# A change to a kernel

A Trainium2 kernel in raw Bass. Each change is traced through the code before it is run; then its result is given, and at the end why.

## The inputs

From the reference program:

~~~python
D_MODEL = 2048
BATCH = 1
SEQ = 256
DEPTH = 2
HEAD_DIM = 128
N_SB_HEADS = D_MODEL // (2 * HEAD_DIM)
N_FOX_HEADS = D_MODEL // (2 * HEAD_DIM)
SB_WIDTH = N_SB_HEADS * HEAD_DIM
FOX_WIDTH = N_FOX_HEADS * HEAD_DIM
IN_WIDTH = 3 * SB_WIDTH + 3 * FOX_WIDTH + N_FOX_HEADS
N_MLA_HEADS = 16
Q_LORA_RANK = 512
KV_LORA_RANK = 512
QK_NOPE_DIM = 128
QK_ROPE_DIM = 64
QK_HEAD_DIM = QK_NOPE_DIM + QK_ROPE_DIM
V_HEAD_DIM = 128
DOWN_WIDTH = Q_LORA_RANK + KV_LORA_RANK + QK_ROPE_DIM
D_FF = 4 * D_MODEL
BLOCK_Q = 128
ROPE_THETA = 10000.0
EPS = 1e-6
FORGET_BIAS_CENTER = 3.0
N_EVEN = (DEPTH + 1) // 2
N_ODD = DEPTH // 2
kernel_name = "hybrid_stickbreak_fox_mla_sqrelu"
_drawn_inputs = setup_inputs
def setup_inputs(seed: int = 0) -> dict:
    key = jax.random.key(seed)
    ks = jax.random.split(key, 24)
    def dense(k, shape, fan_in):
        return jax.random.normal(k, shape, jnp.float32) * (fan_in ** -0.5)
    def gain(k, shape):
        return 1.0 + 0.02 * jax.random.normal(k, shape, jnp.float32)
    x = jax.random.normal(ks[0], (BATCH, SEQ, D_MODEL), jnp.float32)
    offsets = jax.random.randint(ks[1], (BATCH, 1), 0, 2048, dtype=jnp.int32)
    positions = offsets + jnp.arange(SEQ, dtype=jnp.int32)[None, :]
    return {
        "x": x,
        "positions": positions,
        "ln_mix_g": gain(ks[2], (DEPTH, D_MODEL)),
        "ln_mlp_g": gain(ks[3], (DEPTH, D_MODEL)),
        "sf_w_in": dense(ks[4], (N_EVEN, D_MODEL, IN_WIDTH), D_MODEL),
        "sf_b_f": FORGET_BIAS_CENTER + 0.1 * jax.random.normal(ks[5], (N_EVEN, N_FOX_HEADS), jnp.float32),
        "fox_q_g": gain(ks[6], (N_EVEN, HEAD_DIM)),
        "fox_k_g": gain(ks[7], (N_EVEN, HEAD_DIM)),
        "sf_w_o": dense(ks[8], (N_EVEN, SB_WIDTH + FOX_WIDTH, D_MODEL), SB_WIDTH + FOX_WIDTH),
        "mla_w_down": dense(ks[9], (N_ODD, D_MODEL, DOWN_WIDTH), D_MODEL),
        "mla_q_a_g": gain(ks[10], (N_ODD, Q_LORA_RANK)),
        "mla_kv_a_g": gain(ks[11], (N_ODD, KV_LORA_RANK)),
        "mla_w_uq": dense(ks[12], (N_ODD, Q_LORA_RANK, N_MLA_HEADS * QK_HEAD_DIM), Q_LORA_RANK),
        "mla_w_ukv": dense(ks[13], (N_ODD, KV_LORA_RANK, N_MLA_HEADS * (QK_NOPE_DIM + V_HEAD_DIM)), KV_LORA_RANK),
        "mla_q_g": gain(ks[14], (N_ODD, QK_HEAD_DIM)),
        "mla_k_g": gain(ks[15], (N_ODD, QK_HEAD_DIM)),
        "mla_w_o": dense(ks[16], (N_ODD, N_MLA_HEADS * V_HEAD_DIM, D_MODEL), N_MLA_HEADS * V_HEAD_DIM),
        "mlp_w_up": dense(ks[17], (DEPTH, D_MODEL, D_FF), D_MODEL),
        "mlp_w_down": dense(ks[18], (DEPTH, D_FF, D_MODEL), D_FF),
    }
def setup_inputs(seed=0):
    import zlib
    import numpy as np
    out = dict(_drawn_inputs(seed))
    spreads = {}
    factors = {'ln_mix_g': 3.981,
     'sf_b_f': 40.848,
     'fox_q_g': 8.0,
     'fox_k_g': 8.0,
     'mla_q_a_g': 8.0,
     'mla_kv_a_g': 8.0,
     'mla_q_g': 8.0,
     'mla_k_g': 8.0}
    for name, (base, spread) in spreads.items():
        noise = np.random.default_rng([zlib.crc32(name.encode()), seed]).standard_normal(out[name].shape)
        drawn = base * np.exp(spread * noise) if base else spread * noise
        out[name] = __import__('jax').numpy.asarray(drawn.astype(out[name].dtype))
    for name, factor in factors.items():
        out[name] = (out[name] * factor).astype(out[name].dtype)
    return out
~~~

## The kernel

This version passes the check below. Parts that the changes do not touch are left out, as marked.

~~~python
from contextlib import ExitStack
import math
import numpy as np
import concourse.bass as bass
from concourse import mybir
F32 = mybir.dt.float32
F32R = mybir.dt.float32r
I32 = mybir.dt.int32
ALU = mybir.AluOpType
ACT = mybir.ActivationFunctionType
AX_X = mybir.AxisListType.X
P = 128
T = 256
TT = T // P
D = 2048
KT = D // P
HD = 128
NHG = 8
D_FF = 8192
NB = D_FF // D
RANK = 512
NOPE, ROPE = 128, 64
HALF = ROPE // 2
QKD = NOPE + ROPE
EPS = 1e-6
THETA = 10000.0
NEG = -1e30
SB_SCALE = HD ** -0.5
MLA_SCALE = QKD ** -0.5
N = 512
AHEAD = 4
SLOTS = 4
GROUPS = 4
def plan_chunks():
    def full(matrix, col, width=N, k_tiles=KT):
        return [(matrix, 4, 4 * P * l, col, width) for l in range(k_tiles // 4)]
# ... lines 37 to 54 left out
MLP_PIECES = NB * 64
# ... lines 56 to 59 left out
P_END = P_MLP1 + MLP_PIECES
def pieces_of(chunks, start):
    out, n = {}, start
    for _, _, loads in chunks:
        for _, kts, _, _, width in loads:
            out[n] = out[n + 1] = (kts // 2, width)
            n += 2
    return out
SHAPES = {**pieces_of(MIX0, P_MIX0), **pieces_of(MIX1, P_MIX1)}
def shape_of(n):
    return SHAPES.get(n, (2, N))
def chunk_starts(chunks, start):
    out, n = {}, start
    for name, _, loads in chunks:
        out[name] = n
        n += 2 * len(loads)
    return out
# ... lines 77 to 81 left out
DOWN_BANK = (4, 6, 0, 2)
GAIN_COL = (0, 32, 16, 48)
NORM_ADDED = (0, ADDED_WO0, ADDED_MLP0 + 4 * (NB - 1), ADDED_WO1)
def rows_bank(no):
    return 2 * ((no if no < len(ROWS0) else no - len(ROWS0)) % 2)
def out_bank(c):
    return 2 * ((c + 1) % 2)
def up_set(c):
    return (c + 1) % 2
def plan_steps():
    plan = {}
    def at(n, *steps):
        plan.setdefault(n, []).extend(steps)
    base = [AT0[f"q{g}"] for g in range(GROUPS)]
    for g in range(GROUPS):
        for e in range(4 if g else 0):
            h = 4 * (g - 1) + e
            for what, j in (("scores", 0), ("probs", 2), ("out", 4)):
                at(base[g] + 6 * e + j, (what, h))
        at(base[g] + 12, ("turn", 4 * g))
        at(base[g] + 14, ("turn", 4 * g + 1))
        at(base[g] + 20, ("turn", 4 * g + 2))
        at(base[g] + 22, ("turn", 4 * g + 3))
    o = AT0["o0"]
    for e in range(4):
        at(o + e + 2, ("probs", 12 + e))
    for e in range(4):
        at(min(o + e + 3, o + 5), ("out", 12 + e))
    for e in range(4):
        at(o + e, ("scores", 12 + e))
    at(2, ("square_x", 0))
    at(4, ("square_x", 1))
    at(5, ("first_r", 0))
    at(6, ("gains", 0))
    at(9, ("angles", 0))
    at(11, ("sines", 0))
    for o in (AT0["o0"], AT1["o0"]):
        for c in range(3):
            at(o + 8 * (c + 1) + 2, ("turn_x", c))
    at(AT1["ckv"] + 2, ("turn_x", 3))
    at(AT1["ckv"] + 4, ("norm_rows", 0))
    at(AT1["cq"] + 3, ("turn_c", 0))
    at(AT1["cq"] + 5, ("turn_c", 1))
    at(AT1["ukv0"], ("turn_c", 2), ("turn_c", 3))
    for g in range(8):
        b = [AT1[f"ukv{g + i}"] if g + i < 8 else AT1["o0"] for i in range(2)]
        k, q, ropes = (16 + 3 * g + i for i in range(3))
        if g < 7:
            at(b[1] + 1, ("turn", k))
            at(b[1] + 2, ("turn", q))
            at(b[1] + 3, ("turn", ropes))
    for g in range(6):
        b = [AT1[f"ukv{g + i}"] if g + i < 8 else AT1["o0"] + 4 * (g + i - 8) for i in range(4)]
        h = 16 + 2 * g
        at(b[2] + 1, ("scores", h))
        at(b[2] + 2, ("scores", h + 1))
        at(b[2] + 3, ("probs", h))
        at(b[3], ("out", h), ("probs", h + 1))
        at(b[3] + 1, ("out", h + 1))
    o = AT1["o0"]
    at(o, ("scores", 28), ("turn", 37))
    at(o + 1, ("turn", 38), ("scores", 29))
    at(o + 2, ("turn", 39), ("probs", 28))
    at(o + 3, ("out", 28), ("probs", 29), ("scores", 30))
    at(o + 4, ("out", 29), ("probs", 30), ("scores", 31))
    at(o + 5, ("probs", 31), ("out", 30), ("out", 31))
    for at_, chunks in ((AT0, MIX0), (AT1, MIX1)):
        for name, kind, loads in chunks:
            if kind == "rows":
                at(at_[name] + 2 * len(loads) - 1, ("rows", name))
            elif kind == "narrow":
                at(at_[name] + 1, ("narrow", name))
                at(at_[name] + 2, ("rows", name))
    for n in (AT0["o0"] - 1, AT0["o0"] + 5, AT1["o0"] - 1, AT1["o0"] + 5):
        at(n, ("split", 0))
    plan[AT1["o0"] - 1].sort(key=lambda step: ("turn", "rows", "probs", "split").index(step[0]))
    for n in [*range(P_MIX0, P_MLP0), *range(P_MIX1, P_MLP1)]:
        if not any(what == "split" for what, _ in plan.get(n, [])):
            plan.setdefault(n, []).insert(0, ("split", 0))
    return plan
STEPS = plan_steps()
def steps_after(n):
    return STEPS.get(n, [])
def build(nc, x, positions, ln_mix_g, ln_mlp_g, sf_w_in, sf_b_f, fox_q_g, fox_k_g, sf_w_o,
          mla_w_down, mla_q_a_g, mla_kv_a_g, mla_w_uq, mla_w_ukv, mla_q_g, mla_k_g, mla_w_o,
          mlp_w_up, mlp_w_down, out):
    matrices = {"w_in": sf_w_in[0], "w_o": sf_w_o[0], "w_down": mla_w_down[0], "w_ukv": mla_w_ukv[0],
                "w_uq": mla_w_uq[0], "mla_w_o": mla_w_o[0]}
    with ExitStack() as ctx:
        def sb(name, shape, dt=F32):
            return ctx.enter_context(nc.sbuf_tensor(name, shape, dt))
        def sem(name):
            return ctx.enter_context(nc.semaphore(name))
        x_tok = sb("x_tok", [P, TT, D])
        h = sb("h", [P, KT, 2, T], F32R)
        a = sb("a", [P, KT, 2, T], F32R)
        raw = sb("raw", [P, SLOTS, 4 * N])
        halves = sb("halves", [P, SLOTS, 2, 2 * N], F32R)
        nat = sb("nat", [P, 2, TT, N])
        mix = sb("mix", [P, 8192])
        heads = sb("heads", [P, 7, 3 * P])
        side = sb("side", [P, 4, P])
        ident = sb("ident", [P, P])
        ones = sb("ones", [P, P])
        tri_ge = sb("tri_ge", [P, P])
        tri_le = sb("tri_le", [P, P])
        ones_gt = sb("ones_gt", [P, 2 * P])
        sb_mask = sb("sb_mask", [P, 3 * P])
        sm_mask = sb("sm_mask", [P, 3 * P])
        gains = sb("gains", [P, 76])
        q_gain = sb("q_gain", [P, 2])
        rope_g = sb("rope_g", [P, 2, ROPE])
        b_f = sb("b_f", [P, NHG])
        fl = sb("fl", [P, 3, TT, NHG])
        log_f = sb("log_f", [P, TT, NHG])
        pos_i = sb("pos_i", [P, TT], I32)
        pos_f = sb("pos_f", [P, TT])
        inv_freq = sb("inv_freq", [P, HALF])
        rope_c = sb("rope_c", [P, 2, TT, ROPE])
        rope_s = sb("rope_s", [P, 2, TT, ROPE])
        kpe_ss = sb("kpe_ss", [P, TT])
        st = sb("st", [P, 4, 8])
        ss_x = sb("ss_x", [P, TT])
        ss_c = sb("ss_c", [P, TT, 4])
        r2_tok = sb("r2_tok", [P, TT])
        r_tok = sb("r_tok", [P, TT])
        mx = sb("mx", [P, 2, 2])
        nmx = sb("nmx", [P, 2, 2])
        row_sum = sb("row_sum", [P, 2, 2])
        row_inv = sb("row_inv", [P, 2, 2])
        qT = mix[:, 0:2048].rearrange("p (b h t) -> p b h t", b=2, h=4)
        kT = mix[:, 2048:4096].rearrange("p (b h t) -> p b h t", b=2, h=4)
        v_tok = mix[:, 4096:6144].rearrange("p (b s n) -> p b s n", b=2, s=TT)
        qT1 = mix[:, 0:1024].rearrange("p (b h t) -> p b h t", b=2, h=2)
        kT1 = mix[:, 1024:2048].rearrange("p (b h t) -> p b h t", b=2, h=2)
        rT1 = mix[:, 2048:3072].rearrange("p (b w t) -> p b w t", b=2, w=2)
        kv_tok = mix[:, 3072:6144].rearrange("p (b s h w n) -> p b s h w n", b=3, s=TT, h=2, w=2)
        q_tok = mix[:, 6144:6912].rearrange("p (s h n) -> p s h n", s=TT, h=2)
        k_tok = mix[:, 6912:7424].rearrange("p (s h n) -> p s h n", s=TT, h=2)
        q_rot = mix[:, 7424:7936].rearrange("p (w s h n) -> p w s h n", w=2, s=TT, h=2)
        k_rot = mix[:, 7936:8192].rearrange("p (s h n) -> p s h n", s=TT, h=2)
        o_buf = nat[:, 1, :, T:2 * T]
        narrow_t = nat[:, 0, 0]
        sq_tok = nat[:, 0].rearrange("p s n -> p (s n)")[:, 0:4 * QKD].rearrange("p (m n) -> p m n", m=4)
        gain_in = nat[0:32, 0, 0, 0:P], nat[0:44, 0, 1, 0:P]
        decay = side[:].rearrange("p (b s) t -> p b s t", b=2)
        kpe = side[:, 0].rearrange("p (s n) -> p s n", s=TT)
        kpe_r = side[:, 1].rearrange("p (s n) -> p s n", s=TT)
        kpe_t = side[:, 2].rearrange("p (s n) -> p s n", s=TT)
        ang = heads[:, 2, 0:2 * TT * HALF].rearrange("p (w s n) -> p w s n", w=2, s=TT)
        trig_n = heads[:, 3, 0:TT * HALF].rearrange("p (s n) -> p s n", s=TT)
        trig = heads[:, 4, 0:2 * TT * HALF].rearrange("p (w s n) -> p w s n", w=2, s=TT)
        s_buf = nat[:, 0].rearrange("p s (k t) -> p (s k) t", t=T)
        y_buf = nat[:, 1].rearrange("p s (k t) -> p (s k) t", t=T)
        zm, e0, sp, w_t = (lambda b: heads[:, b], heads[:, 2], lambda b: heads[:, 3 + b], lambda b: heads[:, 5 + b])
        def out_on_pool(n):
            return 16 <= n < 30
        def latent_tile(k):
            return a[:, 12 + k] if k < 4 else h[:, k]
        psum = ctx.enter_context(nc.psum_tensor("psum", [P, 8, N], F32))
        SCORES, PROBS, OUT, TURN = psum[:, 4], psum[:, 5], psum[:, 6], psum[:, 7]
        raw_loaded = [sem(f"raw_loaded{i}") for i in range(SLOTS)]
        x_loaded = [sem(f"x_loaded{c}") for c in range(4)]
        first_loaded = sem("first_loaded")
        gain0_loaded = sem("gain0_loaded")
        pos_loaded, gains_loaded, vecs_loaded = sem("pos_loaded"), sem("gains_loaded"), sem("vecs_loaded")
        hi_done, lo_done = sem("hi_done"), sem("lo_done")
        pieces_used = sem("pieces_used")
        r_ready = sem("r_ready")
        rows_read, cols_read = sem("rows_read"), sem("cols_read")
        right_read = sem("right_read")
        consts = sem("consts")
        const_step = sem("const_step")
        x_turned, h_hi = sem("x_turned"), sem("h_hi")
        gains_turned, gains_ready = sem("gains_turned"), sem("gains_ready")
        y_done, y_hi = sem("y_done"), sem("y_hi")
        split_done = sem("split_done")
        x_added = sem("x_added")
        sq_done = sem("sq_done")
        rows_stat, rows_ln = sem("rows_stat"), sem("rows_ln")
        squared = sem("squared")
        narrow_out, narrow_done = sem("narrow_out"), sem("narrow_done")
        normed = sem("normed")
        trig_args, trig_done, rope_ready = sem("trig_args"), sem("trig_done"), sem("rope_ready")
        logf_in, logf_abs, logf_ln, logf_ready = sem("logf_in"), sem("logf_abs"), sem("logf_ln"), sem("logf_ready")
        turned, turn_read = sem("turned"), sem("turn_read")
        c_turned, c_hi, c_ready = sem("c_turned"), sem("c_hi"), sem("c_ready")
        q_scaled, q_roped = sem("q_scaled"), sem("q_roped")
        pool_step = sem("pool_step")
        scores_done, scores_read = sem("scores_done"), sem("scores_read")
        decay_ready = sem("decay_ready")
        max_ready = sem("max_ready")
        exp_done = sem("exp_done")
        probs_ready = sem("probs_ready")
        probs_turned, probs_read, probs_t = sem("probs_turned"), sem("probs_read"), sem("probs_t")
        out_done, out_hi, out_ready = sem("out_done"), sem("out_hi"), sem("out_ready")
        out_copied = sem("out_copied")
        rk_ready, k_scaled = sem("rk_ready"), sem("k_scaled")
        act_step, dve_step = sem("act_step"), sem("dve_step")
        x_half, out_stored = sem("x_half"), sem("out_stored")
        block = ctx.enter_context(nc.Block())
        def flat(kts, width):
            return kts * width
        def narrow(n):
            return shape_of(n)[1] in (NHG, ROPE)
        def raw_piece(n):
            kts, width = shape_of(n)
            size = flat(kts, width)
            piece = raw[:, (n // 2) % SLOTS, (n % 2) * size:(n % 2 + 1) * size]
            return piece.rearrange("p (k n) -> p k n", k=kts) if narrow(n) else piece
        def narrow_piece(n):
            kts, width = shape_of(n)
            return halves[:, n % SLOTS].rearrange("p w n -> p (w n)")[:, 0:2 * kts * width]\
                .rearrange("p (k w n) -> p k w n", k=kts, w=2)
        def half_piece(n, which):
            kts, width = shape_of(n)
            if narrow(n):
                return narrow_piece(n)[:, :, which]
            return halves[:, n % SLOTS, which, 0:flat(kts, width)]
        gain_rows = [(ln_mlp_g.rearrange("l (k p) -> (l k) p", p=P), 0, 32),
                     (mla_q_a_g.rearrange("a (k p) -> (a k) p", p=P), 34, 4),
                     (mla_kv_a_g.rearrange("a (k p) -> (a k) p", p=P), 38, 4),
                     (fox_q_g, 32, 1), (fox_k_g, 33, 1), (mla_q_g[:, 0:NOPE], 42, 1), (mla_k_g[:, 0:NOPE], 43, 1)]
        @block.sync
        def _(sp_):
            def free_slot(load, extra=0):
                if load >= SLOTS:
                    sp_.wait_ge(lo_done, 2 * load - 2 * SLOTS + 2 + 2 * extra)
                    if not isinstance(extra, int):
                        sp_.nop()
            def straight(chunks, load):
                for _, _, loads in chunks:
                    for matrix, kts, row, col, width in loads:
                        free_slot(load)
                        dst = raw[:, load % SLOTS, 0:kts * width].rearrange("p (k n) -> p k n", k=kts)
                        src = matrices[matrix][row:row + kts * P, col:col + width].rearrange("(k p) n -> p k n", p=P)
                        if load == 0:
                            sp_.dma_start(dst[:, 0:2], src[:, 0:2]).then_inc(first_loaded, 16)
                            load_x(1)
                            sp_.dma_start(dst[:, 2:4], src[:, 2:4]).then_inc(raw_loaded[0], 16)
                            load_x(2)
                            load_x(3)
                        else:
                            sp_.dma_start(dst, src).then_inc(raw_loaded[load % SLOTS], 16)
                        load += 1
                        if load == 2:
                            for src, first, count in gain_rows:
                                sp_.dma_start(gain_in[1][first:first + count], src).then_inc(gains_loaded, 16)
                            sp_.dma_start(pos_i[:], positions[0].rearrange("(s p) -> p s", p=P),
                                          allow_slow_non_contiguous=True).then_inc(pos_loaded, 16)
                            for dst, src in ((rope_g[:, 0, :], mla_q_g[0, NOPE:QKD]),
                                             (rope_g[:, 1, :], mla_k_g[0, NOPE:QKD]), (b_f[:], sf_b_f[0])):
                                sp_.dma_start(dst, src.partition_broadcast(P)).then_inc(vecs_loaded, 16)
            def mlp(layer, load0):
                w_up, w_down = mlp_w_up[layer], mlp_w_down[layer]
                with sp_.Fori(0, NB) as b:
                    for c in range(8):
                        for l in range(4):
                            load = load0 + 4 * c + l
                            free_slot(load, 32 * b)
                            dst = raw[:, load % SLOTS].rearrange("p (k n) -> p k n", k=4)
                            if c < 4:
                                src = w_up[4 * P * l:4 * P * (l + 1), bass.ds(b * D + c * N, N)]
                            else:
                                src = w_down[bass.ds(b * D + 4 * P * l, 4 * P), (c - 4) * N:(c - 3) * N]
                            sp_.dma_start(dst, src.rearrange("(k p) n -> p k n", p=P))\
                               .then_inc(raw_loaded[load % SLOTS], 16)
            def load_x(c):
                cols = slice(c * N, (c + 1) * N)
                sp_.dma_start(x_tok[:, :, cols], x[0, :, cols].rearrange("(s p) n -> p s n", p=P))\
                   .then_inc(x_loaded[c], 16)
            load_x(0)
            straight(MIX0, 0)
            mlp(0, P_MLP0 // 2)
            straight(MIX1, P_MIX1 // 2)
            mlp(1, P_MLP1 // 2)
            final = ADDED_MLP1 + 4 * (NB - 1)
            for c in range(3):
                cols = slice(c * N, (c + 1) * N)
                sp_.wait_ge(x_added, final + c + 1)
                sp_.dma_start(out[0, :, cols].rearrange("(s p) n -> p s n", p=P), x_tok[:, :, cols])\
                   .then_inc(out_stored, 16)
            sp_.wait_ge(x_half, 1)
            sp_.dma_start(out[0, 0:P, 3 * N:], x_tok[:, 0, 3 * N:]).then_inc(out_stored, 16)
            sp_.wait_ge(x_added, final + 4)
            sp_.dma_start(out[0, P:T, 3 * N:], x_tok[:, 1, 3 * N:]).then_inc(out_stored, 16)
            sp_.wait_ge(out_stored, 80)
        @block.gpsimd
        def _(pool):
            made = [0]
            def own(ins):
                made[0] += 1
                ins.then_inc(const_step, 1)
                pool.wait_ge(const_step, made[0])
            own(pool.memset(ident[:], 0.0))
            pool.affine_select(out=ident[:], in_=ident[:], compare_op=ALU.not_equal, fill=1.0, base=0,
                               pattern=[[-1, P]], channel_multiplier=1).then_inc(consts, 1)
            own(pool.memset(ones[:], 1.0))
            pool.memset(ones_gt[:, 0:P], 1.0)
            own(pool.memset(sb_mask[:], 0.0))
            own(pool.memset(sm_mask[:], 0.0))
            pool.affine_select(out=tri_ge[:], in_=ones[:], compare_op=ALU.is_ge, fill=0.0, base=0,
                               pattern=[[-1, P]], channel_multiplier=1)
            pool.affine_select(out=tri_le[:], in_=ones[:], compare_op=ALU.is_ge, fill=0.0, base=0,
                               pattern=[[1, P]], channel_multiplier=-1)
            pool.affine_select(out=ones_gt[:, P:2 * P], in_=ones[:], compare_op=ALU.is_gt, fill=0.0, base=0,
                               pattern=[[-1, P]], channel_multiplier=1)
            for c in (0, 2 * P):
                pool.affine_select(out=sb_mask[:, c:c + P], in_=sb_mask[:, c:c + P], compare_op=ALU.is_gt,
                                   fill=NEG, base=0, pattern=[[1, P]], channel_multiplier=-1)
                last = pool.affine_select(out=sm_mask[:, c:c + P], in_=sm_mask[:, c:c + P], compare_op=ALU.is_ge,
                                          fill=NEG, base=0, pattern=[[-1, P]], channel_multiplier=1)
            last.then_inc(consts, 1)
            pool.wait_ge(logf_ready, 1)
            for n in range(NHG):
                if n >= 2:
                    pool.wait_ge(scores_done, NHG + n - 1)
                for tt in range(TT):
                    ins = pool.tensor_scalar(decay[:, n % 2, tt], tri_le[:], log_f[:, tt, n:n + 1], None, ALU.mult)
                ins.then_inc(decay_ready, 1)
            pool.wait_ge(rope_ready, 1)
            step = [0]
            def mine(ins):
                step[0] += 1
                ins.then_inc(pool_step, 1)
                pool.wait_ge(pool_step, step[0])
            def split_out(n):
                pool.wait_ge(out_copied, n - 15)
                mine(pool.tensor_copy(a[:, n % KT, 0], o_buf[:, n % 2]))
                pool.tensor_tensor(a[:, n % KT, 1], o_buf[:, n % 2], a[:, n % KT, 0].bitcast(F32), ALU.subtract)\
                    .then_inc(out_ready, 1)
            for g in range(8):
                pool.wait_ge(rk_ready, g + 1)
                rk = st[:, 3, 4:8].rearrange("p (s h) -> p s h", s=TT).unsqueeze(3)
                pool.tensor_tensor(k_tok, kv_tok[:, g % 3, :, :, 0], rk.broadcast_to([P, TT, 2, NOPE]), ALU.mult)\
                    .then_inc(k_scaled, 1)
                if g:
                    pool.wait_ge(turned, 16 + 3 * g)
                pool.tensor_tensor(k_rot, kpe_r.unsqueeze(2).broadcast_to([P, TT, 2, ROPE]),
                                   rk.broadcast_to([P, TT, 2, ROPE]), ALU.mult)
                pool.wait_ge(q_scaled, g + 1)
                for tt in range(TT):
                    q = q_tok[:, tt, :, NOPE:QKD]
                    cs = rope_c[:, 0, tt].unsqueeze(1).broadcast_to([P, 2, ROPE])
                    s1 = rope_s[:, 0, tt, 0:HALF].unsqueeze(1).broadcast_to([P, 2, HALF])
                    s2 = rope_s[:, 0, tt, HALF:ROPE].unsqueeze(1).broadcast_to([P, 2, HALF])
                    pool.tensor_tensor(q_rot[:, 0, tt], q, cs, ALU.mult)
                    pool.tensor_tensor(q_rot[:, 1, tt, :, 0:HALF], q[:, :, HALF:ROPE], s1, ALU.mult)
                    ins = pool.tensor_tensor(q_rot[:, 1, tt, :, HALF:ROPE], q[:, :, 0:HALF], s2, ALU.mult)
                mine(ins)
                pool.tensor_tensor(q_rot[:, 0], q_rot[:, 0], q_rot[:, 1], ALU.add).then_inc(q_roped, 1)
                pool.wait_ge(q_roped, g + 1)
                if g >= 2:
                    split_out(16 + 2 * (g - 2))
                    split_out(16 + 2 * (g - 2) + 1)
            for n in (28, 29):
                split_out(n)
        @block.scalar
        def _(act):
            own_steps = [0]
            def own(ins):
                own_steps[0] += 1
                ins.then_inc(act_step, 1)
                act.wait_ge(act_step, own_steps[0])
            def split_hi(n, extra=0):
                if n == 0:
                    act.wait_ge(first_loaded, 16)
                elif n % 2 == 0 or n == 1:
                    act.wait_ge(raw_loaded[(n // 2) % SLOTS], 16 * (n // 2 // SLOTS + 1) + 16 // (2 * SLOTS) * extra)
                if n >= SLOTS:
                    act.wait_ge(pieces_used, n - SLOTS + 1 + extra)
                nc.scalar.copy(half_piece(n, 0), raw_piece(n)).then_inc(hi_done, 1)
            powers = [0]
            def power(m):
                powers[0] += 1
                act.wait_ge(rows_stat, powers[0])
                own(nc.scalar.activation(st[:, 3, 0:m], st[:, 1, 0:m], ACT.Ln))
                nc.scalar.activation(st[:, 2, 0:m], st[:, 3, 0:m], ACT.Exp, scale=-0.5).then_inc(rows_ln, 1)
            act.dma_start(gain_in[0], ln_mix_g.rearrange("l (k p) -> (l k) p", p=P)).then_inc(gain0_loaded, 16)
            act.preload_act_table_set("natural_log_exp_and_others")
            def square_x(tt):
                for c in range(4):
                    act.wait_ge(x_loaded[c], 16)
                own(nc.scalar.activation(a[:, 8 * tt:8 * tt + 4].rearrange("p k s t -> p (k s t)"), x_tok[:, tt],
                                         ACT.Square, accum_out=ss_x[:, tt:tt + 1]))
            def square_chunk(norm, c):
                act.wait_ge(x_added, NORM_ADDED[norm] + c + 1)
                for tt in range(TT):
                    ins = nc.scalar.activation(nat[:, 0, tt], x_tok[:, tt, c * N:(c + 1) * N], ACT.Square,
                                               accum_out=ss_c[:, tt, c:c + 1])
                ins.then_inc(sq_done, 1)
            def h_rounded(norm, c, bank):
                act.wait_ge(x_turned, 4 * norm + c + 1)
                for i in range(4):
                    k = 4 * c + i
                    col = GAIN_COL[norm] + k
                    ins = nc.scalar.activation(h[:, k, 0], psum[:, bank + i // 2, (i % 2) * T:(i % 2 + 1) * T], ACT.Copy,
                                               scale=gains[:, col:col + 1])
                ins.then_inc(h_hi, 1)
            def turned_x(norm, c, bank):
                act.wait_ge(gains_ready, 2)
                square_chunk(norm, c)
                h_rounded(norm, c, bank)
            act.wait_ge(gains_ready, 1)
            h_rounded(0, 0, 0)
            split_hi(0)
            split_hi(1)
            h_rounded(0, 1, 2)
            split_hi(2)
            split_hi(3)
            h_rounded(0, 2, 4)
            h_rounded(0, 3, 6)
            def evict(dst, src, scale=None):
                if scale is None:
                    return nc.scalar.copy(dst, src)
                return nc.scalar.activation(dst, src, ACT.Copy, scale=scale)
            def square_rows(pairs):
                for src, junk, total, scale in pairs:
                    ins = nc.scalar.activation(junk, src, ACT.Square, accum_out=total,
                                               **({} if scale is None else {"scale": scale}))
                ins.then_inc(squared, 1)
            def narrow_copy(name, last_piece, no):
                act.wait_ge(pieces_used, last_piece + 1)
                width = shape_of(last_piece)[1]
                nc.scalar.copy(narrow_t[0:2 * width], psum[0:2 * width, rows_bank(no)]).then_inc(narrow_out, 1)
            def rows(name, last_piece, no):
                if name in ("f", "kpe"):
                    act.wait_ge(narrow_done, 1 + (name == "kpe"))
                    act.wait_ge(r_ready, 1 + (name == "kpe"))
                    for tt in range(TT):
                        dst, width = (fl[:, 0, tt], NHG) if name == "f" else (kpe[:, tt], ROPE)
                        ins = evict(dst, psum[:, rows_bank(no) + 1, tt * width:(tt + 1) * width], r_tok[:, tt:tt + 1])
                else:
                    ins = wide_rows(name, last_piece, no)
                ins.then_inc(rows_read, 1)
                if name == "uq7":
                    act.wait_ge(rows_read, no + 1)
                    square_rows([(q_tok[:, tt, e], sq_tok[:, 2 * tt + e], st[:, 0, 2 * tt + e:1 + 2 * tt + e], None)
                                 for tt in range(TT) for e in range(2)])
                if name == "f":
                    act.wait_ge(logf_in, 1)
                    own(nc.scalar.activation(fl[:, 2], fl[:, 1], ACT.Abs))
                    own(nc.scalar.activation(fl[:, 0], fl[:, 2], ACT.Exp, scale=-1.0))
                    nc.scalar.activation(fl[:, 2], fl[:, 0], ACT.Ln, bias=1.0).then_inc(logf_ln, 1)
                if name in ("q2", "k2", "q3", "k3"):
                    power(8)
                elif name in ("ckv", "cq"):
                    power(TT)
                elif name[:2] == "uq":
                    power(8)
            def wide_rows(name, last_piece, no):
                act.wait_ge(pieces_used, last_piece + 1)
                act.wait_ge(r_ready, 1 + (no >= len(ROWS0)))
                banks = [psum[:, rows_bank(no) + tt] for tt in range(TT)]
                if name in ("ckv", "cq"):
                    square_rows([(banks[tt], mix[:, 7168 + tt * N:7168 + (tt + 1) * N], st[:, 0, tt:tt + 1],
                                  r_tok[:, tt:tt + 1]) for tt in range(TT)])
                elif name[:3] == "ukv":
                    square_rows([(banks[tt][:, 2 * e * HD:2 * e * HD + NOPE], nat[:, 1, tt, e * NOPE:(e + 1) * NOPE],
                                  st[:, 0, 4 + 2 * tt + e:5 + 2 * tt + e], None) for tt in range(TT) for e in range(2)])
                elif name[:2] == "uq":
                    if int(name[2]):
                        act.wait_ge(turned, 16 + 3 * int(name[2]))
                    if name != "uq7":
                        square_rows([(banks[tt][:, e * QKD:(e + 1) * QKD], sq_tok[:, 2 * tt + e],
                                      st[:, 0, 2 * tt + e:1 + 2 * tt + e], None) for tt in range(TT) for e in range(2)])
                elif name in ("q2", "k2", "q3", "k3"):
                    square_rows([(banks[tt][:, e * HD:(e + 1) * HD], mix[:, 6144 + (4 * tt + e) * HD:6144 + (4 * tt + e + 1) * HD],
                                  st[:, 0, 4 * tt + e:4 * tt + e + 1], r_tok[:, tt:tt + 1]) for tt in range(TT) for e in range(4)])
                for tt in range(TT):
                    r = r_tok[:, tt:tt + 1]
                    if name[0] in "qk":
                        ins = evict(nat[:, "qk".index(name[0]), tt], banks[tt], r)
                    elif name[0] == "v":
                        ins = evict(v_tok[:, int(name[1]) % 2, tt], banks[tt], r)
                    elif name == "ckv":
                        ins = evict(nat[:, 0, tt], banks[tt], r)
                    elif name == "cq":
                        ins = evict(nat[:, 1, tt], banks[tt], r)
                    elif name[:3] == "ukv":
                        ins = evict(kv_tok[:, int(name[3]) % 3, tt].rearrange("p h w n -> p (h w n)"), banks[tt])
                    else:
                        ins = evict(q_tok[:, tt].rearrange("p h n -> p (h n)"), banks[tt][:, 0:2 * QKD])
                return ins
            def turn(t):
                if t < 16:
                    act.wait_ge(turned, t + 1)
                    g, what, half = t // 4, (t % 4) // 2, t % 2
                    dst = (qT, kT)[what][:, g % 2, 2 * half:2 * half + 2]
                    scale = ((SB_SCALE, None), (q_gain[:, 0:1], gains[:, 65:66]))[g // 2][what]
                    evict(dst, TURN.rearrange("p (h t) -> p h t", h=2), scale).then_inc(turn_read, 1)
            def turn_c(n):
                act.wait_ge(c_turned, n + 1)
                for i in range(2):
                    k = 2 * n + i
                    col = (70 if n < 2 else 66) + k % 4
                    ins = nc.scalar.activation(latent_tile(k)[:, 0], psum[:, 7 - n % 2, i * T:(i + 1) * T], ACT.Copy,
                                               scale=gains[:, col:col + 1])
                ins.then_inc(c_hi, 1)
# ... lines 581 to 593 left out
            def probs(n):
                b = n % 2
                if n < NHG:
                    act.wait_ge(probs_read, n + 1)
                    nc.scalar.activation(w_t(b), zm(b), ACT.Exp).then_inc(probs_t, 1)
                else:
                    act.wait_ge(probs_turned, n + 1)
                    nc.scalar.copy(w_t(b), PROBS[:, 0:3 * P]).then_inc(probs_t, 1)
            def head_out(n):
                act.wait_ge(out_done, n + 1)
                if not out_on_pool(n):
                    nc.scalar.copy(a[:, n % KT, 0], OUT[:, 0:T]).then_inc(out_hi, 1)
                else:
                    if n >= 18:
                        act.wait_ge(out_ready, n - 1)
                    nc.scalar.copy(o_buf[:, n % 2], OUT[:, 0:T]).then_inc(out_copied, 1)
            def right_half(set_, end):
                act.wait_ge(pieces_used, end)
                nc.scalar.copy(s_buf, psum[:, 4 * set_:4 * set_ + 4, T:2 * T]).then_inc(right_read, 1)
# ... lines 613 to 662 left out
            def mlp(layer):
                mlp_block(layer, 0, 0)
                with act.Fori(0, NB - 2) as blk:
                    mlp_block(layer, 1, blk)
                mlp_block(layer, NB - 1, 0)
# ... lines 668 to 672 left out
        def _(dve):
            own_steps = [0]
            def own(ins):
                own_steps[0] += 1
                ins.then_inc(dve_step, 1)
                dve.wait_ge(dve_step, own_steps[0])
            v = nc.vector
            def split_lo(n, extra=0):
                dve.wait_ge(hi_done, n + 1 + extra)
                v.tensor_tensor(half_piece(n, 1), raw_piece(n), half_piece(n, 0).bitcast(F32), ALU.subtract)\
                 .then_inc(lo_done, 1)
            stats = [0]
            def power(m, inv_count):
                v.tensor_scalar(st[:, 1, 0:m], st[:, 0, 0:m], inv_count, EPS, ALU.mult, ALU.add).then_inc(rows_stat, 1)
                stats[0] += 1
                dve.wait_ge(rows_stat, stats[0])
                dve.wait_ge(rows_ln, stats[0])
                own(v.tensor_tensor(st[:, 3, 0:m], st[:, 2, 0:m], st[:, 2, 0:m], ALU.mult))
                own(v.tensor_tensor(st[:, 3, 0:m], st[:, 3, 0:m], st[:, 1, 0:m], ALU.mult))
                own(v.tensor_scalar(st[:, 3, 0:m], st[:, 3, 0:m], -0.5, 1.5, ALU.mult, ALU.add))
            def h_split(norm, c, bank):
                dve.wait_ge(h_hi, 4 * norm + c + 1)
                for i in range(4):
                    k = 4 * c + i
                    col = GAIN_COL[norm] + k
                    ins = v.scalar_tensor_tensor(out=h[:, k, 1], in0=psum[:, bank + i // 2, (i % 2) * T:(i % 2 + 1) * T],
                                                 scalar=gains[:, col:col + 1], in1=h[:, k, 0].bitcast(F32),
                                                 op0=ALU.mult, op1=ALU.subtract)
                ins.then_inc(split_done, 1)
            for i in range(HALF):
                v.memset(inv_freq[:, i:i + 1], float(np.float32(THETA ** (-i / HALF))))
            def angles():
# ... lines 705 to 715 left out
                for stride in (4096.0, 1.0):
                    own(v.tensor_scalar(trig_n, ang[:, 0], 1.0 / (2 * math.pi * stride), magic, ALU.mult, ALU.add))
                    own(v.tensor_scalar(trig_n, trig_n, -magic, None, ALU.add))
                    for part in parts:
                        own(v.scalar_tensor_tensor(out=ang[:, 0], in0=trig_n, scalar=-part * stride, in1=ang[:, 0],
                                                   op0=ALU.mult, op1=ALU.add))
                own(v.tensor_scalar(ang[:, 1], ang[:, 0], math.pi / 2, None, ALU.add))
                own(v.tensor_scalar(trig_n, ang[:, 1], math.pi, -2 * math.pi, ALU.is_gt, ALU.mult))
                own(v.tensor_tensor(ang[:, 1], ang[:, 1], trig_n, ALU.add))
                limit = float(np.nextafter(np.float32(math.pi), np.float32(0)))
                v.tensor_scalar(ang, ang, limit, -limit, ALU.min, ALU.max).then_inc(trig_args, 1)
# ... lines 727 to 729 left out
            def other_gains():
                dve.wait_ge(gains_turned, 2)
                own(v.tensor_copy(gains[:, 32:76], psum[:, 7, 0:44]))
                v.tensor_scalar(q_gain[:, 0:1], gains[:, 64:65], SB_SCALE, None, ALU.mult)
                v.tensor_scalar(q_gain[:, 1:2], gains[:, 74:75], MLA_SCALE, None, ALU.mult).then_inc(gains_ready, 1)
# ... lines 735 to 742 left out
            def rope_tables():
                dve.wait_ge(trig_done, 1)
                dve.wait_ge(vecs_loaded, 16 * 3)
                for i, scale in ((0, MLA_SCALE), (1, 1.0)):
                    g1 = rope_g[:, i, 0:HALF].unsqueeze(1).broadcast_to([P, TT, HALF])
                    g2 = rope_g[:, i, HALF:ROPE].unsqueeze(1).broadcast_to([P, TT, HALF])
                    for dst, j, s, g in ((rope_c[:, i, :, 0:HALF], 1, scale, g1), (rope_c[:, i, :, HALF:ROPE], 1, scale, g2),
                                         (rope_s[:, i, :, 0:HALF], 0, -scale, g2), (rope_s[:, i, :, HALF:ROPE], 0, scale, g1)):
                        ins = v.scalar_tensor_tensor(out=dst, in0=trig[:, j], scalar=s, in1=g, op0=ALU.mult, op1=ALU.mult)
                ins.then_inc(rope_ready, 1)
                dve.wait_ge(rope_ready, 1)
            def first_r():
                dve.wait_ge(act_step, 2)
                own(v.tensor_copy(st[:, 0, 0:TT], ss_x[:]))
                power(TT, 1.0 / D)
                v.tensor_tensor(r_tok[:], st[:, 3, 0:TT], st[:, 2, 0:TT], ALU.mult).then_inc(r_ready, 1)
            normed_no = [0]
            def rows(name, no):
                if name == "f":
                    dve.wait_ge(rows_read, no + 1)
                    bias = b_f[:].unsqueeze(1).broadcast_to([P, TT, NHG])
                    v.tensor_tensor(fl[:, 1], fl[:, 0], bias, ALU.add).then_inc(logf_in, 1)
                    dve.wait_ge(logf_in, 1)
                    dve.wait_ge(logf_ln, 1)
# ... lines 767 to 788 left out
                elif name == "kpe":
                    dve.wait_ge(rows_read, no + 1)
                    own(v.tensor_tensor(kpe_t, kpe, kpe, ALU.mult))
                    own(v.tensor_reduce(kpe_ss[:], kpe_t, AX_X, ALU.add))
                    v.tensor_tensor(kpe_r, kpe, rope_c[:, 1], ALU.mult)
                    v.tensor_tensor(kpe_t[:, :, 0:HALF], kpe[:, :, HALF:ROPE], rope_s[:, 1, :, 0:HALF], ALU.mult)
                    own(v.tensor_tensor(kpe_t[:, :, HALF:ROPE], kpe[:, :, 0:HALF], rope_s[:, 1, :, HALF:ROPE], ALU.mult))
                    own(v.tensor_tensor(kpe_r, kpe_r, kpe_t, ALU.add))
                elif name[:2] == "uq":
                    g = int(name[2])
                    q = q_tok.rearrange("p s h n -> p (s h) n")
                    dve.wait_ge(squared, 6 + 2 * g + 2)
                    own(v.tensor_tensor(st[:, 0, 4:8].rearrange("p (s h) -> p s h", s=TT),
                                        st[:, 0, 4:8].rearrange("p (s h) -> p s h", s=TT),
                                        kpe_ss[:].unsqueeze(2).broadcast_to([P, TT, 2]), ALU.add))
                    power(8, 1.0 / QKD)
                    v.tensor_tensor(st[:, 3], st[:, 3], st[:, 2], ALU.mult).then_inc(rk_ready, 1)
# ... lines 806 to 809 left out
            def norm_rows():
                dve.wait_ge(sq_done, 8)
                own(v.tensor_reduce(st[:, 0, 0:TT], ss_c[:], AX_X, ALU.add))
                power(TT, 1.0 / D)
                v.tensor_tensor(r_tok[:], st[:, 3, 0:TT], st[:, 2, 0:TT], ALU.mult).then_inc(r_ready, 1)
            def turn(t):
                dve.wait_ge(turned, t + 1)
                g, what = (t - 16) // 3, (t - 16) % 3
                dst = (kT1, qT1, rT1)[what][:, g % 2]
                src = TURN.rearrange("p (h t) -> p h t", h=2)
                if what == 2:
                    ins = v.tensor_copy(dst, src)
                else:
                    ins = v.tensor_scalar(dst, src, (gains[:, 75:76], q_gain[:, 1:2])[what], None, ALU.mult)
                ins.then_inc(turn_read, 1)
            def turn_c(n):
                dve.wait_ge(c_hi, n + 1)
                for i in range(2):
                    k = 2 * n + i
                    col = (70 if n < 2 else 66) + k % 4
                    tile = latent_tile(k)
                    ins = v.scalar_tensor_tensor(out=tile[:, 1], in0=psum[:, 7 - n % 2, i * T:(i + 1) * T],
                                                 scalar=gains[:, col:col + 1], in1=tile[:, 0].bitcast(F32),
                                                 op0=ALU.mult, op1=ALU.subtract)
                ins.then_inc(c_ready, 1)
            def scores(n, piece):
                b = n % 2
                dve.wait_ge(scores_done, n + 1)
                if n < NHG:
                    v.tensor_tensor(zm(b), SCORES[:, 0:3 * P], sb_mask[:], ALU.add).then_inc(scores_read, 1)
                    dve.wait_ge(scores_read, n + 1)
                    split_lo(piece)
                    dve.wait_ge(exp_done, n + 1)
                    v.scalar_tensor_tensor(out=sp(b), in0=zm(b), scalar=0.0, in1=e0, op0=ALU.max, op1=ALU.add)\
                     .then_inc(probs_ready, 1)
                else:
                    for i, c0, c1 in ((0, 0, P), (1, P, 3 * P)):
                        ins = v.tensor_tensor_reduce(out=zm(b)[:, c0:c1], in0=SCORES[:, c0:c1], in1=sm_mask[:, c0:c1],
                                                     scale=1.0, scalar=-3.0e38, op0=ALU.add, op1=ALU.max,
                                                     accum_out=mx[:, b, i:i + 1])
                    ins.then_inc(scores_read, 1)
# ... lines 851 to 858 left out
            def probs(n):
                if n < NHG:
                    b = n % 2
                    dve.wait_ge(probs_turned, n + 1)
                    v.tensor_tensor(zm(b), zm(b), PROBS[:, 0:3 * P], ALU.subtract).then_inc(probs_read, 1)
            def head_out(n):
                if not out_on_pool(n):
                    dve.wait_ge(out_hi, n + 1 if n < 16 else n - 13)
                    v.tensor_tensor(a[:, n % KT, 1], OUT[:, 0:T], a[:, n % KT, 0].bitcast(F32), ALU.subtract)\
                     .then_inc(out_ready, 1)
            def mixer(chunks, start, rows_no, norm):
                n = start
                for name, kind, loads in chunks:
                    for j in range(2 * len(loads)):
                        fill = any(what == "scores" for what, _ in steps_after(n))
                        if kind == "cols" and j == 2 * len(loads) - 1:
                            c = int(name[1])
                            dve.wait_ge(pieces_used, n + 1)
                            for tt in range(TT):
                                xc = x_tok[:, tt, c * N:(c + 1) * N]
                                ins = v.tensor_tensor(xc, xc, psum[:, out_bank(c) + tt], ALU.add)
                            ins.then_inc(x_added, 1)
                        for what, arg in steps_after(n):
# ... lines 882 to 909 left out
            def inverse_square(layer):
                dve.wait_ge(sq_done, 4 + 8 * layer)
                own(v.tensor_reduce(st[:, 0, 0:TT], ss_c[:], AX_X, ALU.add))
                own(v.tensor_scalar(st[:, 1, 0:TT], st[:, 0, 0:TT], 1.0 / D, EPS, ALU.mult, ALU.add))
                own(v.reciprocal(r2_tok[:], st[:, 1, 0:TT]))
            def mlp_block(layer, b0, blk):
                base = (P_MLP0, P_MLP1)[layer] + 64 * b0
                up0 = (UP0, UP1)[layer] + 4 * b0
                for c in range(4):
# ... lines 919 to 925 left out
                    dve.wait_ge(right_read, up0 + c + 1 + 4 * blk)
                    v.tensor_tensor(s_buf, psum[:, bank:bank + 4, 0:T], s_buf, ALU.add).then_inc(cols_read, 1)
                    dve.wait_ge(cols_read, up0 + c + 1 + 4 * blk)
                    v.scalar_tensor_tensor(out=y_buf, in0=s_buf, scalar=0.0, in1=s_buf, op0=ALU.max,
# ... lines 930 to 934 left out
                for c in range(4):
                    for j in range(8):
                        n = base + 32 + 8 * c + j + AHEAD
                        if j == 7:
                            dve.wait_ge(pieces_used, base + 32 + 8 * c + 8 + 64 * blk)
                            for tt in range(TT):
                                xc = x_tok[:, tt, c * N:(c + 1) * N]
                                ins = v.scalar_tensor_tensor(out=xc, in0=psum[:, DOWN_BANK[c] + tt],
                                                             scalar=r2_tok[:, tt:tt + 1], in1=xc,
                                                             op0=ALU.mult, op1=ALU.add)
                                if layer == 1 and b0 == NB - 1 and c == 3 and tt == 0:
                                    ins.then_inc(x_half, 1)
# ... lines 947 to 951 left out
            def mlp(layer):
                mlp_block(layer, 0, 0)
                with dve.Fori(0, NB - 2) as blk:
                    mlp_block(layer, 1, blk)
                mlp_block(layer, NB - 1, 0)
# ... lines 957 to 961 left out
        def _(pe):
# ... lines 963 to 977 left out
            def piece_narrow(n, kt0, no):
                for i in range(shape_of(n)[0]):
                    k = kt0 + i
                    w = narrow_piece(n)[:, i].rearrange("p w n -> p (w n)")
                    last = mm(psum[0:w.shape[1], rows_bank(no)], w, h[:, k].rearrange("p s t -> p (s t)"),
                              start=(k == 0), stop=(k == KT - 1))
                return last
            def narrow_back(name, no):
                width = NHG if name == "f" else ROPE
                pe.wait_ge(narrow_out, 1 + (name == "kpe"))
                terms = [(s, w) for s in range(2) for w in range(2)]
                for tt in range(TT):
                    for s, w in terms:
                        ins = mm(psum[:, rows_bank(no) + 1, tt * width:(tt + 1) * width],
                                 narrow_t[0:2 * width, s * T + tt * P:s * T + (tt + 1) * P],
                                 ident[0:2 * width, w * width:(w + 1) * width],
                                 start=((s, w) == terms[0]), stop=((s, w) == terms[-1]))
                ins.then_inc(narrow_done, 1)
# ... lines 996 to 1012 left out
            def turn_x(c, bank):
                for i in range(4):
                    k = 4 * c + i
                    for tt in range(TT):
                        col = (i % 2) * T + tt * P
                        ins = nc.tensor.transpose(psum[:, bank + i // 2, col:col + P],
                                                  x_tok[:, tt, k * P:(k + 1) * P], ident[:])
                ins.then_inc(x_turned, 1)
# ... lines 1021 to 1025 left out
            def other_gains():
                pe.wait_ge(gains_loaded, 16 * len(gain_rows))
                pe.wait_ge(split_done, 4)
                nc.tensor.transpose(psum[:, 7, 0:44], gain_in[1], ident[0:44, 0:44]).then_inc(gains_turned, 1)
# ... lines 1030 to 1050 left out
            def turn_c(n):
                pe.wait_ge(normed, 5 + n // 2)
                if n >= 2:
                    pe.wait_ge(c_ready, n - 1)
                w = nat[:, n // 2]
                for i in range(2):
                    for tt in range(TT):
                        k = 2 * (n % 2) + i
                        ins = nc.tensor.transpose(psum[:, 7 - n % 2, i * T + tt * P:i * T + (tt + 1) * P],
                                                  w[:, tt, k * P:(k + 1) * P], ident[:])
                ins.then_inc(c_turned, 1)
            def scores(n):
# ... lines 1063 to 1078 left out
                if n < 16:
                    pe.wait_ge(decay_ready, n - NHG + 1)
                    d = decay[:, n % 2]
                    gt = ones_gt[:, P:2 * P]
                    mm(first, q[:, 0:P], k[:, 0:P], start=True, stop=False)
                    mm(first, d[:, 0], gt, start=False, stop=True)
                    mm(second, q[:, P:T], k, start=True, stop=False)
                    mm(second[:, 0:P], log_f[:, 0, n - NHG:n - NHG + 1].broadcast_to([P, P]), gt, start=False, stop=False)
                    mm(second, d[:, 1], ones_gt[:], start=False, stop=True).then_inc(scores_done, 1)
                else:
                    mm(first, q[:, 0:P], k[:, 0:P], start=True, stop=False)
# ... lines 1090 to 1206 left out
            def mlp(layer):
                mlp_block(layer, 0, 0)
                with pe.Fori(0, NB - 2) as blk:
                    mlp_block(layer, 1, blk)
                mlp_block(layer, NB - 1, 0)
# ... lines 1212 to 1216 left out
_INS = ["x", "positions", "ln_mix_g", "ln_mlp_g", "sf_w_in", "sf_b_f", "fox_q_g", "fox_k_g", "sf_w_o",
        "mla_w_down", "mla_q_a_g", "mla_kv_a_g", "mla_w_uq", "mla_w_ukv", "mla_q_g", "mla_k_g",
        "mla_w_o", "mlp_w_up", "mlp_w_down"]
def kernel(**inputs):
# ... lines 1221 to 1226 left out
    for name in _INS:
        arr = _np.ascontiguousarray(inputs[name])
        arrays[f"in_{name}"] = arr
        args.append(nc.dram_tensor(f"in_{name}", arr.shape, _mybir.dt.from_np(arr.dtype), kind="ExternalInput").ap())
    out = nc.dram_tensor("out_x", (1, T, D), F32, kind="ExternalOutput").ap()
# ... lines 1232 to 1235 left out
~~~

## The check

Each version is built for the chip and then run in the instruction-level simulator with its race detector on. The run must end, and the outputs must be finite and agree with the reference within bounds. A version can fail by a data race, a semaphore race, a deadlock, NaN or inf, wrong values, a read of memory that it has not written, or a refusal by the build. The simulator fills memory that was never written with NaN and refuses most reads of bytes that still belong to an earlier tile.

## Change 1, to the kernel above

~~~diff
--- before.py
+++ after.py
@@ -251,6 +251,7 @@
         rows_read, cols_read = sem("rows_read"), sem("cols_read")
         right_read = sem("right_read")
         consts = sem("consts")
+        consts2 = sem("consts2")
         const_step = sem("const_step")
         x_turned, h_hi = sem("x_turned"), sem("h_hi")
         gains_turned, gains_ready = sem("gains_turned"), sem("gains_ready")
@@ -399,6 +400,9 @@
                 for tt in range(TT):
                     ins = pool.tensor_scalar(decay[:, n % 2, tt], tri_le[:], log_f[:, tt, n:n + 1], None, ALU.mult)
                 ins.then_inc(decay_ready, 1)
+            acc_loaded = consts2
+            pool.dma_start(ones_gt[:], x[0, 0:P, 0:2 * P], accum_op=ALU.add).then_inc(consts2, 16)
+            pool.wait_ge(consts2, 16)
             pool.wait_ge(rope_ready, 1)
             step = [0]
             def mine(ins):
~~~

### Trace

1. The diff, hunk by hunk.
 - Hunk 1 adds one semaphore, `consts2 = sem("consts2")`.
 - Hunk 2 sits on the Pool queue, after the decay loop and before `pool.wait_ge(rope_ready, 1)`. It names `acc_loaded = consts2`, an alias that nothing printed uses. It then starts an accumulating DMA from `x[0, 0:P, 0:2 * P]` into `ones_gt[:]`, incrementing `consts2` by 16, and waits for 16. It touches `ones_gt` ([P, 256] F32, SBUF), the DRAM input `x` and `consts2`.

2. The semaphore. `consts2` has one incrementer, the new DMA, and one waiter, `pool.wait_ge(consts2, 16)`. The value goes from 0 to 16 once. The Trainium skill's DMA page says the full 16 means that all data landed, so Pool proceeds only after the write. The printed semaphores number well under the 256 on the core, of which some are reserved. No semaphore race or hang arises from this pair.

3. Legality of the DMA. Source: x is [1, 256, 2048], so `x[0, 0:128, 0:256]` is [128, 256], in bounds, F32. Destination: `ones_gt` is `sb("ones_gt", [P, 2 * P])`, also [128, 256] F32. There is no cast. The DMA is issued on `gpsimd`, and the DMA page ties per-element accumulate to that software path, so the engine is the allowed one. Each destination element is named once. No refusal is seen here.

4. Bytes read by the accumulate. The accumulate reads `ones_gt` before adding. Its two halves are written by `pool.memset(ones_gt[:, 0:P], 1.0)` and by the `affine_select` into `ones_gt[:, P:2 * P]`. Both come before `last.then_inc(consts, 1)` on Pool, well ahead of the loop. The bytes are initialised, so this is not an unwritten read.

5. Who reads `ones_gt`? In PE `scores(n)`, branch `if n < 16` (forget-gate heads 8 to 15): `gt = ones_gt[:, P:2 * P]`, then `mm(first, d[:, 0], gt, ...)`, the matmul of the broadcast `log_f` with `gt`, and `mm(second, d[:, 1], ones_gt[:], ...)`. The signal `.then_inc(scores_done, 1)` is on that last matmul. So every head from 8 to 15 reads both halves. Question: have all eight heads finished reading when the DMA starts?

6. The decay loop by hand, Pool index n from 0 to 7, head 8 + n.
 - n = 0 and 1: no wait on `scores_done`; `decay_ready` becomes 1, then 2.
 - n = 2: waits `scores_done >= 9`, so heads 0 to 8 are scored; `decay_ready` becomes 3.
 - n = 4: waits for 11, heads 0 to 10; `decay_ready` becomes 5.
 - n = 7: waits `scores_done >= 14`, heads 0 to 13; `decay_ready` becomes 8.
 Right after n = 7 the DMA is issued. The largest count Pool has waited for is 14, so heads 14 and 15 need not have been scored.

7. The PE side. `scores(14)` waits `decay_ready >= 14 - 8 + 1 = 7`; `scores(15)` waits `decay_ready >= 8`. The eighth increment comes from Pool's last `tensor_scalar` before the DMA, so head 15's matmuls can start only from the point at which the DMA may also start. Nothing printed makes PE wait on `consts2`, and its only named wait is Pool's. Nothing makes Pool wait for `scores_done` 15 or 16 before the DMA. So the write to `ones_gt` is unordered with the `ones_gt` reads of heads 14 and 15. Part of PE `scores` is left out, but the wait on `decay_ready` and the operands are printed.

8. Could the later wait close it? `pool.wait_ge(rope_ready, 1)` follows the DMA, and a wait after the write cannot order it after the reads. Engines run independent streams, as the Trainium skill's architecture overview says, so only a semaphore could. The suspicion stands.

9. Values. `plan_steps` puts head 15's scores at `o + 3` in the output projection, after heads 12 to 14 at `o` to `o + 2`, so there is time for the DMA to land first. Then `ones_gt` holds mask plus x, and head 15's decay sums are finite, but wrong wherever `log_f` is not zero. That would be seen only in the final comparison.

10. The other source access: `x` is only read, by `load_x` and the new DMA, so no conflict exists there. `rope_ready` comes from VectorE's `rope_tables`, and no printed wait there depends on Pool's new wait, so no cycle appears.

11. Weighing. The unordered DMA write against PE reads of `ones_gt` for heads 14 and 15 exists on every schedule and is met during the run. Any wrong values of step 9 come later, at the comparison. The forecast is that the race detector stops this version on `ones_gt`.

Verdict before the run: it fails with a data race (chance of passing: 3 in 100).

### Result

The version failed with a data race.

~~~text
RaceCondition: Single-core race (core 0)
READ(ones_gt) without proper synchronization with prior op WRITE(ones_gt) that updates consts2 to 16, but this READ only waited on consts2 >= 0. The prior op is SDMA packets on SWDGE queue 0 (qPoolDynamic) engines 0,1,2,3,4,5,6,7,8,9,10,11,12,13,14,15 (#0 on engine 0).
Prior Instruction I-953 :  PL DMACopy out=[dt.float32@ones_gt_set:[[256, 128], [1, 256]]] in=[dt.float32@in_x_set:[[2048, 128], [1, 256]]] queue=qPoolDynamic mode=Copy oob_is_err=True cce_op=AluOpType.add single_packet=False ant_dge_precooked=False  update:S[consts2]+=16
Current Instruction I-8128 :  PE Matmult out=[dt.float32@psum_set+2048:[[4096, 128], [1, 128]]] in=[dt.float32@ones_gt_set+128:[[256, 128], [1, 128]], dt.float32@side_set:[[512, 128], [1, 128]]] start_tensor_calc=False stop_tensor_calc=True tile_size=(128, 128) tile_position=(0, 0) 
~~~

## Trying a fix

Steps 6 and 7 found this fault. The message's unwaited write is the `consts2` DMA. Its read at `psum` + 2048, of `ones_gt` + 128 and `side` + 0, is `mm(first, d[:, 0], gt, ...)` for an even head, hence 14. A repair must hold the DMA until head 15's scores are done; a PE wait on `consts2` would feed altered masks.

~~~diff
--- before.py
+++ after.py
@@ -401,4 +401,5 @@
                     ins = pool.tensor_scalar(decay[:, n % 2, tt], tri_le[:], log_f[:, tt, n:n + 1], None, ALU.mult)
                 ins.then_inc(decay_ready, 1)
+            pool.wait_ge(scores_done, 2 * NHG)
             acc_loaded = consts2
             pool.dma_start(ones_gt[:], x[0, 0:P, 0:2 * P], accum_op=ALU.add).then_inc(consts2, 16)
~~~

Count 16 of `scores_done` comes from head 15's last matmul, behind every printed read of `ones_gt`, so the DMA changes it only when it is no longer needed. Pool has already given all eight `decay_ready` increments, so PE can reach that count and no cycle forms. Later increments follow the counted ones on PE. The remaining risk is a later read of `ones_gt` in left-out PE lines, which is unlikely because every printed PE read of `ones_gt` is in the branch `if n < 16`. Chance of passing: 93 in 100.

The patched version passed the check.

The pass confirms that `pool.wait_ge(scores_done, 2 * NHG)` closes the race and that Pool's longer wait makes no deadlock; the patched version was not run on a chip. The patch cures the fault and keeps the whole DMA, giving up only its overlap with the scoring of heads 14 and 15. The forecast guessed that left-out PE lines do not read `ones_gt` later; the race detector reported no such conflict. No printed line repeats the slip.

## Why change 1 failed

The deciding rule, from the Trainium skill's architecture overview, is that engines synchronize only through semaphores. Before the change `ones_gt` was constant after Pool's `consts` signal, so no printed line had to order a later write behind its readers.

Results on a chip could be wrong where `log_f` is not zero: if the DMA landed before those reads, x added to the mask would corrupt the scores of heads 14 and 15 (not run).

The trace in hindsight. Steps 6 and 7 decided it, and both hold: the counts 9, 11 and 14, and the PE thresholds 7 and 8. Step 9 is a timing guess and names only head 15, though head 14's read is equally unordered; the run stopped at the race, so no wrong values were seen. Step 7 leaned on a partly left-out `scores`; the message's `consts2 >= 0` settles that this read had no wait on the DMA.

To carry over. When a DMA into a shared constant is added after a producer loop that runs ahead of its consumer, compare the last consumer count waited for with the number of consumers; a wait on the DMA's own semaphore by the issuing engine does not by itself order another engine's reads.
